# A change to a kernel

A Trainium2 kernel in raw Bass. Each change is traced through the code before it is run; then its result is given, and at the end why.

## The inputs

From the reference program:

~~~python
D_MODEL = 1024
BATCH = 1
SEQ = 512
DEPTH = 1
DEC_BATCH = 8
DEC_SEQ = 1
PAST_LEN = 1024
PAGE_SIZE = 128
D_RNN = D_MODEL
LRU_BLOCKS = 16
LRU_BW = D_RNN // LRU_BLOCKS
CONV_W = 4
LRU_C = 8.0
N_HEADS = 8
HEAD_DIM = 64
N_KV = 2
GROUP = N_HEADS // N_KV
D_Q = N_HEADS * HEAD_DIM
D_KV = N_KV * HEAD_DIM
ROPE_DIM = HEAD_DIM // 4
ROPE_THETA = 500000.0
CMP_LEN = 32
CMP_STRIDE = 16
CMP_HID = 256
SLC_BLOCK = 64
N_SEL = 16
WINDOW = 512
Q_BLOCK = 64
N_EXPERTS = 32
TOP_K = 4
D_FF = D_MODEL
SWIGLU_LIMIT = 7.0
SWIGLU_ALPHA = 1.702
EPS = 1e-6
NEG = -1e30
BIG = 1e30
kernel_name = 'hawk_nsa_moe_step'
~~~

The reference program's inputs, by name, type and shape:

~~~text
x_prompt: float32 [1, 512, 1024]
x_sample: float32 [8, 1, 1024]
page_table: int32 [8, 8]
cache_k_cmp: float32 [1, 80, 128, 2, 64]
cache_v_cmp: float32 [1, 80, 128, 2, 64]
cache_k_slc: float32 [1, 80, 128, 2, 64]
cache_v_slc: float32 [1, 80, 128, 2, 64]
cache_k_win: float32 [1, 8, 512, 2, 64]
cache_v_win: float32 [1, 8, 512, 2, 64]
state_h: float32 [1, 8, 1024]
state_conv: float32 [1, 8, 3, 1024]
g_mix: float32 [1, 1024]
w_in: float32 [1, 1024, 5400]
conv_w: float32 [1, 4, 1024]
conv_b: float32 [1, 1024]
lru_wa: float32 [1, 16, 64, 64]
lru_ba: float32 [1, 16, 64]
lru_wx: float32 [1, 16, 64, 64]
lru_bx: float32 [1, 16, 64]
lru_lambda: float32 [1, 1024]
g_q: float32 [1, 64]
g_k_cmp: float32 [1, 64]
g_k_slc: float32 [1, 64]
g_k_win: float32 [1, 64]
cmp_pos_k: float32 [1, 32, 64]
cmp_w1_k: float32 [1, 32, 64, 256]
cmp_w2_k: float32 [1, 256, 64]
cmp_pos_v: float32 [1, 32, 64]
cmp_w1_v: float32 [1, 32, 64, 256]
cmp_w2_v: float32 [1, 256, 64]
w_proj_a: float32 [1, 1024, 1024]
w_proj_b: float32 [1, 512, 1024]
w_out: float32 [1, 1024, 1024]
g_ffn: float32 [1, 1024]
router_w: float32 [1, 1024, 32]
router_b: float32 [1, 32]
exp_w_up: float32 [1, 32, 1024, 2048]
exp_b_up: float32 [1, 32, 2048]
exp_w_down: float32 [1, 32, 1024, 1024]
exp_b_down: float32 [1, 32, 1024]
~~~

## The kernel

This version passes the check below. Parts that the changes do not touch are left out, as marked.

~~~python
from contextlib import ExitStack
import math
import numpy as np
import concourse.bass as bass
from concourse import mybir
ALU = mybir.AluOpType
ACT = mybir.ActivationFunctionType
AX = mybir.AxisListType.X
# ... lines 9 to 14 stand in the diff
NPR = 512
NSA = 8
NT = NPR + NSA
HN = NT // 2
QT_N = NPR // P
TT = QT_N + 1
# ... lines 21 to 24 left out
HD = 64
NKV = 2
NG = 4
NH = NKV * NG
NROW = NSA * NH
NHN = NH + 3 * NKV
QC = NH * HD
KVC = 6 * NKV * HD
TC = QC + KVC + 3 * NH
LP = 8
NCH = 32
CHS = PAST // 16
CF = 256
WIN = 512
NE = 32
# ... lines 40 to 45 left out
NEG = -1e30
EPS = 1e-6
LIMIT = 7.0
# ... lines 49 to 55 stand in the diff
    def __init__(self, eng, own):
        self.eng, self.own, self.n, self.last = eng, own, {}, None
    def __call__(self, ins, sem=None):
        sem = self.own if sem is None else sem
        self.n[id(sem)] = self.n.get(id(sem), 0) + 1
        ins.then_inc(sem, 1)
        self.last = (sem, self.n[id(sem)])
# ... lines 63 to 71 left out
def build(nc, d):
    ctx = ExitStack()
    with ctx:
        def sb(name, shape, dt=F32):
# ... lines 76 to 86 stand in the diff
        oT = oT_st[:, :].rearrange("p (g t) -> p g t", g=NG)
        ident = sb("ident", [P, P])
        SMALL = 1670
        small = sb("small", [P, SMALL])
        bank = ctx.enter_context(nc.psum_tensor("bank", [P, 8, 512], F32))
# ... lines 92 to 98 left out
        gmix = part(KD)
# ... lines 100 to 117 left out
        lt = part(4 * KD).rearrange("p (x m) -> p x m", x=4)
        ssq = part(TT * NHN).rearrange("p (t h) -> p t h", t=TT)
# ... lines 120 to 136 left out
        NFRONT = j
        eslot = [(NFRONT + c) % NSLOT for c in range(6)]
        ebase = [16 * loads[s] for s in eslot]
# ... lines 140 to 145 left out
        rstd = ring[:, 4 * SLOT + KD * NT:4 * SLOT + KD * NT + NT]
        wtok = slab[:, :].rearrange("p (k n) -> p k n", k=KD)
# ... lines 148 to 150 left out
        Y = slab[:, 12 * NT:20 * NT].rearrange("p (m t) -> p m t", m=KD)
# ... lines 152 to 158 left out
        PT = slab[:, 2048:4096].rearrange("p (b h k) -> p b h k", b=2, h=2)
# ... lines 160 to 183 left out
        kvf = kvraw[:, :, :].rearrange("p t c -> p (t c)")
# ... lines 185 to 205 left out
        posn = qtf[:, 832:832 + RT * NE].rearrange("p (t e) -> p t e", t=RT)
        dst = qtf[:, 992:992 + RT * 4].rearrange("p (t k) -> p t k", t=RT)
        dsti = qtf[:, 1012:1012 + RT * 4].rearrange("p (t k) -> p t k", t=RT)
# ... lines 209 to 241 stand in the diff
        for qt in range(QT_N):
            items.append(("cmp", qt, 0, 0))
            items += [("full", qt, b, g) for b in (1, 2) for g in range(NG)]
            items.append(("out", qt, 0, 0))
        n_full = [sum(x[0] == "full" for x in items[:i + 1]) for i in range(len(items))]
        n_cmp = [sum(x[0] == "cmp" for x in items[:i + 1]) for i in range(len(items))]
# ... lines 248 to 253 stand in the diff
            return P if k < QT_N else NSA
        frees = {"ar0": (S["ar_done"], 4), "ag0": (S["ag_done"], 4), "ar1": (S["ar_done"], 8), "ag1": (S["ag_done"], 8),
                 "xsk": (S["cs_done"], 4), "w1k": (S["cp_done"], 2), "xsv": (S["cs_done"], 8), "w1v": (S["cp_done"], 4),
# ... lines 257 to 261 left out
        before = {}
# ... lines 263 to 269 left out
        def some_pages(eng, dst, pool, signal, first, n):
            with eng.Fori(first // 4, (first + n) // 4) as i:
                rows = [eng.value_load(pagetab[0:1, bass.ds(4 * i + u, 1)].bitcast(I32), min_val=0, max_val=d["n_phys"] - 1)
                        for u in range(4)]
                for u, page in enumerate(rows):
# ... lines 275 to 283 stand in the diff
            def load(name, src):
                slots_free(name)
                sp.dma_start(chunk(name)[:, 0:src.shape[1]], src).then_inc(ring_in[slot_of[name]], 16)
            def load_pages(name, pool, signal, pages=NPAGES):
                slots_free(name)
                some_pages(sp, chunk(name, 2), pool, signal, 0, pages)
# ... lines 290 to 293 left out
            sp.wait_ge(S["page_in"], 16)
            sp.wait_ge(S["rms_free"], 1)
# ... lines 296 to 302 left out
            sp.dma_start(chunk("kwin").rearrange("p (n k) -> p n k", n=NSA), d["k_win"])\
                .then_inc(ring_in[slot_of["kwin"]], 16)
            slots_free("vwin")
            for n in range(NSA):
                sp.dma_start(chunk("vwin")[:, n * WIN:(n + 1) * WIN].rearrange("p (t c) -> p t c", t=4),
                             d["v_win"][n].rearrange("(t p) c -> p t c", p=P)).then_inc(S["vwin_in"], 16)
# ... lines 309 to 319 left out
            def expert_chunk(e, c):
                dst = ring[:, eslot[c] * SLOT:(eslot[c] + 1) * SLOT]
                if c < 4:
                    q = order[c]
                    src = d["w_up"][bass.ds(e * D, D), q * 512:(q + 1) * 512].rearrange("(k p) n -> p k n", p=P)
                    dst = dst.rearrange("p (k n) -> p k n", k=KD)
                else:
                    src = d["w_down"][bass.ds(e * D + (c - 4) * 512, 512), :].rearrange("(f p) n -> p f n", p=P)
                    dst = dst.rearrange("p (f n) -> p f n", f=4)
                sp.dma_start(dst, src).then_inc(ring_in[eslot[c]], 16)
            for c in range(6):
                sp.wait_ge(*frees[owner[eslot[c]]])
                expert_chunk(0, c)
            with sp.Fori(1, NE) as e:
                for c in range(6):
                    sp.wait_ge(S["ring_used"], 6 * e + c - 5)
                    expert_chunk(e, c)
            sp.wait_ge(S["ovf_ready"], 1)
            most = sp.value_load(ovf[0:1, 1:2].bitcast(I32), min_val=0, max_val=NT)
            with sp.If(most > P):
                with sp.Fori(0, NE) as e:
                    for b in range(4):
                        for c in range(6):
                            sp.wait_ge(S["ring_used"], 24 * e + 6 * (NE + b) + c - 5)
                            expert_chunk(e, c)
        @block.tensor
        def _(pe):
            mm = pe.matmul
            def two_halves(pair, lhsT, rhs, first, last):
# ... lines 349 to 359 stand in the diff
                m = fraction(t)
# ... lines 361 to 393 stand in the diff
                    if m % 4 == 0:
# ... lines 395 to 400 stand in the diff
                    r.then_inc(S[done], 1)
                if m >= 1:
                    block_gates(m - 1)
            block_gates(KD - 1)
            def hidden_samples(v):
# ... lines 406 to 413 left out
                pe.wait_ge(ring_in[slot_of[name]], count_of[name])
# ... lines 415 to 471 left out
            def scores(i):
                kind, qt, b, g = items[i]
                if kind == "out":
                    return
                if i >= 2 and items[i - 2][0] == "full":
                    pe.wait_ge(S["att_p"], n_full[i - 2])
                elif i >= 2 and items[i - 2][0] == "cmp":
                    pe.wait_ge(S["att_pc"], n_cmp[i - 2])
# ... lines 480 to 489 left out
                r.then_inc(S["att_s"], 1)
            def turn(i):
                kind, qt, b, g = items[i]
                if kind == "out":
                    pe.wait_ge(S["att_o"], n_v[i])
                elif kind == "full":
                    pe.wait_ge(S["att_p"], n_full[i])
                else:
# ... lines 498 to 505 stand in the diff
                                         ident[:, :])
                elif kind == "cmp":
                    for kv in range(NKV):
                        r = pe.transpose(bank[:, 4, kv * P:(kv + 1) * P], PR[:, i % 2, 0, kv * P:(kv + 1) * P], ident[:, :])
                else:
                    for kv in range(NKV):
                        for t in range(qt + 1):
                            r = pe.transpose(bank[:, 4 + kv, t * P:(t + 1) * P], PR[:, i % 2, kv, t * P:(t + 1) * P],
                                             ident[:, :])
                r.then_inc(S["att_pa"], 1)
            def values(i):
                kind, qt, b, g = items[i]
# ... lines 518 to 525 stand in the diff
                if kind == "cmp":
                    for kv in range(NKV):
                        r = mm(bank[:, o, kv * 256:(kv + 1) * 256], PT[:, i % 2, 0, kv * P:(kv + 1) * P],
# ... lines 529 to 535 left out
                r.then_inc(S["att_pv"], 1)
# ... lines 537 to 550 left out
            pe.wait_ge(S["att_ta"], len(items))
# ... lines 552 to 563 left out
            mm(bank[R, 3, 0:64], rmat[R, :], sw[R, 512:576], start=True, stop=True).then_inc(S["smp_pe"], 1)
# ... lines 565 to 575 left out
            pe.wait_ge(ring_in[slot_of["kwin"]], count_of["kwin"])
# ... lines 577 to 583 left out
            for b, (tiles, vals, dve_at) in enumerate(((NPG, vslc, 4), (4, vwin, 6))):
# ... lines 585 to 593 left out
                else:
                    pe.wait_ge(S["vwin_in"], 16 * NSA)
# ... lines 596 to 601 left out
            pe.transpose(bank[0:HD, 0, 0:NROW], oS[R, :], ident[R, R]).then_inc(S["smp_pe"], 1)
            pe.wait_ge(S["smp_dve"], 9)
            for m in range(KD):
                c = slice((m % 4) * P, (m % 4 + 1) * P)
                for x, (name, done, ks) in enumerate((("ga", "ga_done", KD), ("pa", "pa_done", KD),
# ... lines 607 to 616 left out
                    src = {"pa": Y, "pb": oT}.get(name[:2], xn)
# ... lines 618 to 620 left out
            def out_rows(t):
                if t >= 2:
                    pe.wait_ge(S["xm_ready"], t - 1)
                for h in range(2):
                    w = w8(f"wo{h}")
                    if t == 0:
                        pe.wait_ge(ring_in[slot_of[f"wo{h}"]], count_of[f"wo{h}"])
# ... lines 628 to 657 left out
            def down_biases(t):
# ... lines 659 to 662 left out
                pe.transpose(bank[0:NE, 5, 0:RN], gd[0:RN, :], ident[0:RN, 0:RN]).then_inc(S["gd_turned"], 1)
# ... lines 664 to 681 left out
            def turn_rows(n, par):
                pe.wait_ge(S["xg_in"], 16 * n + 16)
                pe.wait_ge(S["xt_ready"], n + 1)
                for k in range(KD):
                    r = pe.transpose(bank[:, 6 + k // 4, (k % 4) * P:(k % 4 + 1) * P], GX[par][:, k * P:(k + 1) * P], ident[:, :])
                r.then_inc(S["x_turned"], 1)
            def block_of(n, par, following):
                for c in range(4):
                    pe.wait_ge(ring_in[eslot[c]], 16 * n + 16 + ebase[c])
                    if c == 0:
                        pe.wait_ge(S["xt_ready"], n + 2)
                    pe.wait_ge(S["up_read"], 4 * n + c + 1)
                    w = ring[:, eslot[c] * SLOT:(eslot[c] + 1) * SLOT].rearrange("p (k n) -> p k n", k=KD)
                    for f in range(4):
                        for k in range(KD):
                            r = mm(bank[:, c, f * P:(f + 1) * P], w[:, k, f * P:(f + 1) * P], XT[par][:, k, :],
# ... lines 698 to 714 stand in the diff
            pe.wait_ge(S["y0_ready"], RT)
            with pe.Fori(0, NE // 2 - 1) as pair:
                block_of(2 * pair, 0, True)
                block_of(2 * pair + 1, 1, True)
# ... lines 719 to 725 left out
                        turn_rows(4 * e + (NE + b), b % 2)
                        block_of(4 * e + (NE + b), b % 2, False)
        @block.scalar
# ... lines 729 to 742 stand in the diff
                act.wait_ge(S["tok_done"], t + 1)
                fn(qraw[0:m, t, :], bank[0:m, b, :], ACT.Copy)
                fn(kvraw[0:m, t, 0:512], bank[0:m, b + 1, :], ACT.Copy)
# ... lines 746 to 756 stand in the diff
                if m >= 4:
                    act.wait_ge(S["y_ready"], j + 1)
                fn(split(A[:, j, :]), halves(2), ACT.Tanh, scale=0.5, bias=hb[:, 0, m:m + 1]).then_inc(S["th_ready"], 1)
                act.wait_ge(S["i_done"], m + 1)
                fn(split(IX[:, j, :]), halves(3), ACT.Tanh, scale=0.5, bias=hb[:, 1, m:m + 1]).then_inc(S["ti_ready"], 1)
            def decays(g):
# ... lines 763 to 771 left out
                for j in range(4):
                    act.wait_ge(S["gap_ready"], 4 * g + j + 1)
                    fn(V[:, j, :], V[:, j, :], ACT.Sqrt, scale=0.25).then_inc(S["gap_root"], 1)
            act.wait_ge(S["lam_ready"], 2)
            for m in range(KD):
# ... lines 777 to 787 stand in the diff
                    gates_of(m - 1)
                if m == 4:
                    decays(0)
            gates_of(KD - 1)
            decays(1)
            def part_copies(v):
                for u in range(4 * v, 4 * v + 4):
# ... lines 795 to 799 left out
                    fn(p1c[:, u % 2, :], bank[:, 2 * (u % 3) + 1, :], ACT.Copy).then_inc(S["p1_copied"], 1)
            def prompt_parts(v):
                for f in range(2):
# ... lines 803 to 806 left out
                    fn(p1c[:, 0, 0:66], bank[:, 6, 66:132], ACT.Copy).then_inc(S["pp_copied"], 1)
            def gelus(v):
                act.wait_ge(S["ghp_raw"], 2 * v + 2)
                for f in range(2):
# ... lines 811 to 813 left out
                    fn(x, x, ACT.Gelu_apprx_tanh, bias=bias).then_inc(S["gh_gelu"], 1)
# ... lines 815 to 824 left out
            def exponentials(i):
                kind, qt, b, g = items[i]
                if kind == "out":
                    return
                if i >= 2:
                    act.wait_ge(S["att_pa"], i - 1)
                if kind == "cmp":
                    act.wait_ge(S["att_ce"], n_cmp[i])
                    fn(PR[:, i % 2, 0, 0:256], PR[:, i % 2, 0, 0:256], ACT.Exp, scale=SCALE).then_inc(S["att_cs"], 1)
                    return
                act.wait_ge(S["att_max"], n_full[i])
# ... lines 836 to 840 left out
                r.then_inc(S["att_p"], 1)
            def turned(i):
                kind, qt, b, g = items[i]
                act.wait_ge(S["att_pa"], i + 1)
                if kind == "out":
                    fn(oT[:, :, qt * P:(qt + 1) * P], bank[:, 4, :].rearrange("p (g t) -> p g t", g=NG), ACT.Copy)\
                        .then_inc(S["att_ta"], 1)
# ... lines 848 to 861 stand in the diff
                .then_inc(S["smp_act"], 1)
            for b in (1, 2):
                act.wait_ge(S["smp_max"], 1 + b)
                fn(stat[R, 12:13], stat[R, 11:12], ACT.Exp, scale=SCALE, bias=stat[R, 8:9])
                if b == 1:
                    src, out = sw[R, :], sw[R, :]
                else:
                    src, out = bank[R, 7, 1:WIN], sw[R, 1:WIN]
                    act.wait_ge(S["smp_pe"], 6)
                fn(out, src, ACT.Exp, scale=SCALE, bias=stat[R, 8:9], accum_out=stat[R, 9:10]).then_inc(S["smp_act"], 1)
            for m in range(KD):
                for x, done in ((0, "ga_done"), (1, "gb_done")):
# ... lines 874 to 876 left out
                    fn(split(sg[:, x, :]), halves(2 * x), ACT.Tanh, scale=0.5).then_inc(S["sg_ready"], 1)
            for t in range(RT + 2):
# ... lines 879 to 884 left out
                if t < RT:
                    act.wait_ge(S["xm_ready"], t + 1)
                    fn(sq_rows[0:RN, :], xm[0:RN, t % 3, :], ACT.Square, accum_out=stat[0:RN, 0:1]).then_inc(S["ss2"], 1)
                    act.wait_ge(S["ss2"], t + 1)
                    fn(stat[0:RN, 1:2], stat[0:RN, 0:1], ACT.Sqrt, scale=1.0 / D, bias=eps1[0:RN, 0:1]).then_inc(S["rstd2"], 1)
                if t >= 2:
# ... lines 891 to 893 left out
                    fn(gdT[0:NE, 0:RN], bank[0:NE, 5, 0:RN], ACT.Copy).then_inc(S["gd_copied"], 1)
                if 1 <= t <= RT:
                    act.wait_ge(S["ex_in"], t)
                    x = ixf[0:RN, t - 1, :]
                    fn(x, x, ACT.Exp, bias=stat[0:RN, 2:3], accum_out=stat[0:RN, 3:4]).then_inc(S["ex_done"], 1)
            act.sem_inc(S["xt_ready"], 1)
            act.sem_inc(S["y_scaled"], 1)
            def turned_rows(n, par):
                act.wait_ge(S["x_turned"], n + 1)
                fn(XT[par][:, :, :], bank[:, 6:8, :].rearrange("p b (k t) -> p (b k) t", k=4), ACT.Copy)\
                    .then_inc(S["xt_ready"], 1)
            def block_of(n, par, following):
# ... lines 906 to 911 stand in the diff
                fn(YR[par].rearrange("p (b n) -> p b n", b=2), bank[:, 4:6, :], ACT.Copy, scale=entf[par][:, 1:2])\
                    .then_inc(S["y_scaled"], 1)
            turned_rows(0, 0)
            with act.Fori(0, NE // 2 - 1) as pair:
                block_of(2 * pair, 0, True)
# ... lines 917 to 927 left out
        def _(dve):
            v = nc.vector
            mine = Steps(dve, S["dve_steps"])
            def one(ins, sem=None):
# ... lines 932 to 941 stand in the diff
            one(v.tensor_tensor(lt[:, 1, :], lt[:, 1, :], lt[:, 2, :], ALU.mult))
            one(v.tensor_tensor(lt[:, 2, :], lt[:, 1, :], lt[:, 1, :], ALU.mult))
            one(v.memset(lt[:, 3, :], 1.0 / 17))
            for k in range(15, 0, -2):
                one(v.tensor_tensor(lt[:, 3, :], lt[:, 3, :], lt[:, 2, :], ALU.mult))
                one(v.tensor_scalar(lt[:, 3, :], lt[:, 3, :], 1.0 / k, None, ALU.add))
            one(v.tensor_tensor(lt[:, 1, :], lt[:, 1, :], lt[:, 3, :], ALU.mult))
            one(v.tensor_scalar(lt[:, 2, :], lruv[:, :, 7], -1.0, 0.0, ALU.mult, ALU.max))
            one(v.scalar_tensor_tensor(lt[:, 1, :], lt[:, 1, :], 2.0, lt[:, 2, :], ALU.mult, ALU.add))
            one(v.tensor_scalar(c2[:, 0, :], lt[:, 1, :], -4.0, None, ALU.mult))
# ... lines 952 to 964 stand in the diff
                dve.wait_ge(S["tok_copied"], t + 1)
                q = qraw[0:m, t, :].rearrange("p (h c) -> p h c", h=NH)
                kk = kvraw[0:m, t, 0:6 * HD].rearrange("p (h c) -> p h c", h=6)
                mine(v.tensor_tensor(sqt[0:m, 0:NH, :], q, q, ALU.mult))
                one(v.tensor_tensor(sqt[0:m, NH:NHN, :], kk, kk, ALU.mult))
# ... lines 970 to 972 left out
                for x, h0_, h1_ in ((q, 0, NH), (kk, NH, NHN)):
# ... lines 974 to 982 left out
                    mine(v.tensor_tensor(tmp[1], x2, sin, ALU.mult))
                    mine(v.tensor_tensor(tmp[2], x1, sin, ALU.mult))
# ... lines 985 to 996 stand in the diff
                if m >= 2:
                    dve.wait_ge(S["i_done"], m - 1)
                w = [lruv[:, m, k:k + 1] for k in range(8)]
                mine(v.tensor_copy(pconv[:, m, :], xpp[:, b, NPR:NPR + 3]))
                mine(v.tensor_scalar(xc[:, b, 0:NPR], xpp[:, b, 0:NPR], w[0], w[4], ALU.mult, ALU.add))
# ... lines 1002 to 1041 left out
            one(v.tensor_copy(lt[:, 0, 0:1], eps1[:, :]), S["rec_free"])
            def prompt_rows(vv):
                src = kT[:, 0, 0:NPR] if vv == 0 else bank[:, 7, :]
                src = src.rearrange("p (c l two) -> p two l c", c=NCH, l=LP)
# ... lines 1046 to 1073 left out
            for f in range(2):
                for h in range(2):
                    src = ghp[:, 1, f, h * 32:(h + 1) * 32].rearrange("p (o c) -> p o c", o=1).to_broadcast([P, 4, 32])
# ... lines 1077 to 1091 left out
            def maxima(i):
                kind, qt, b, g = items[i]
                if kind == "out":
                    return
                dve.wait_ge(S["att_s"], n_v[i])
                if kind == "cmp":
                    if i >= 2:
                        dve.wait_ge(S["att_pa"], i - 1)
# ... lines 1100 to 1106 left out
                    one(v.tensor_tensor(x, x, mx, ALU.subtract), S["att_ce"])
# ... lines 1108 to 1113 left out
                if i >= 2 and items[i - 2][0] == "full":
                    dve.wait_ge(S["att_p"], n_full[i - 2])
                one(v.tensor_scalar(stat[:, st:st + 2], stat[:, 24:26], -SCALE, None, ALU.mult), S["att_max"])
            def weights(i):
                kind, qt, b, g = items[i]
                if kind == "cmp":
                    dve.wait_ge(S["att_cs"], n_cmp[i])
# ... lines 1121 to 1124 left out
                    one(v.reciprocal(stat[:, 16:24], stat[:, 16:24]))
                    gt = kvraw[:, qt, KVC:KVC + NH].rearrange("p (g v) -> p v g", g=NG)
                    w = stat[:, 16:24].rearrange("p (v g) -> p v g", v=NKV)
                    one(v.tensor_tensor(w, w, gt, ALU.mult))
                    one(v.tensor_tensor(x, x, stat[:, 16:24].rearrange("p (h o) -> p h o", o=1).to_broadcast([P, NH, 32]), ALU.mult),
# ... lines 1130 to 1140 stand in the diff
                    one(v.tensor_tensor(w, w, kvraw[:, qt, c:c + NKV], ALU.mult))
            def outputs(i):
                kind, qt, b, g = items[i]
                if kind == "out":
                    return
                dve.wait_ge(S["att_pv"], n_v[i])
                o = 6 + n_v[i] % 2
                if kind == "cmp":
                    if i:
                        dve.wait_ge(S["att_pa"], i)
# ... lines 1151 to 1170 left out
            dve.wait_ge(S["att_ta"], len(items))
# ... lines 1172 to 1337 left out
            dve.sem_inc(S["up_read"], 4)
            def block_of(n, e, par):
                one_bias = bu2[par]
                v.tensor_copy(one_bias, bup[:, bass.ds(e, 1), :].rearrange("p o c -> p (o c)")).then_inc(S["bias_ready"], 1)
                dve.wait_ge(S["bias_ready"], n + 1)
                for hf in range(2):
                    dve.wait_ge(S["ring_used"], 6 * n + 2 * hf + 1)
# ... lines 1345 to 1348 left out
                    r.then_inc(S["up_read"], 1)
                    dve.wait_ge(S["ring_used"], 6 * n + 2 * hf + 2)
# ... lines 1351 to 1354 left out
                    r.then_inc(S["up_read"], 1)
                    dve.wait_ge(S["up_read"], 4 * n + 2 * hf + 6)
                    v.tensor_scalar(UU[hf], UU[hf], -LIMIT, 1.0, ALU.max, ALU.add).then_inc(S["u_ready"], 1)
                    dve.wait_ge(S["u_ready"], 2 * n + hf + 1)
# ... lines 1359 to 1366 stand in the diff
            dve.wait_ge(S["ovf_ready"], 1)
            most = dve.value_load(ovf[0:1, 1:2].bitcast(I32), min_val=0, max_val=NT)
            with dve.If(most > P):
                with dve.Fori(0, NE) as e:
                    for b in range(4):
                        block_of(4 * e + (NE + b), e, b % 2)
# ... lines 1373 to 1394 stand in the diff
            some_pages(pool, chunk("xsv", 2), d["v_cmp"], S["xsv_in_pool"], NPAGES // 2, NPAGES // 2)
            pool.wait_ge(S["rec_free"], 1)
            pool.wait_ge(S["i_done"], KD)
            dma(w2.rearrange("p v f c -> p (v f c)"), d["w2"]).then_inc(S["w2_in"], 16)
            dma(d["o_h"], hout).then_inc(S["outs_done"], 16)
            dma(d["o_pconv"], pconv).then_inc(S["outs_done"], 16)
            dma(d["o_sconv"], xps).then_inc(S["outs_done"], 16)
            pool.wait_ge(S["ck_copied"], 1)
            dma(smask[0:NROW, :], d["smask"]).then_inc(S["smask_in"], 16)
            pool.wait_ge(S["smp_dve"], 9)
            dma(gffn[:, :], d["g_ffn"]).then_inc(S["router_in"], 16)
            dma(bdn[:, :], d["b_down"]).then_inc(S["router_in"], 16)
            dma(rwt.rearrange("p k e -> p (k e)"), d["router_w"]).then_inc(S["router_in"], 16)
            dma(rcon[:, 0:200], d["rcon"]).then_inc(S["router_in"], 16)
            dma(tokid, d["tokid"]).then_inc(S["router_in"], 16)
            def first_rows_out(t):
                pool.wait_ge(S["y0_ready"], t + 1)
                dma(d["y"][t * RN:(t + 1) * RN, :], xm[0:RN, t % 3, :]).then_inc(y0_out[t % 3], 16)
            pool.wait_ge(S["kv_out"], 16 * (TT + 1))
            for t in range(2):
                dma(xr[0:RN, t, :], d["x_rows"][t * RN:(t + 1) * RN, :]).then_inc(x_rows_in[t], 16)
            pool.wait_ge(S["m_ready"], KD)
            dma(bup.rearrange("p e c -> p (e c)"), d["b_up"]).then_inc(S["bup_in"], 16)
            pool.wait_ge(S["table_in"], 48)
            for t in range(RT + 2):
                if t < RT:
                    pool.wait_ge(S["t_ready"], t + 1)
                    dma(trow[t * RN:(t + 1) * RN, :], tn[0:RN, t % 2, :]).then_inc(t_out[t % 2], 16)
                if t + 2 < RT:
                    dma(xr[0:RN, t % 2, :], d["x_rows"][(t + 2) * RN:(t + 3) * RN, :]).then_inc(x_rows_in[t % 2], 16)
# ... lines 1425 to 1435 left out
            def gather(n, par, row):
                dma(ent[par][:, :], table[bass.ds(row, P), :]).then_inc(S["ent_in"], 16)
                pool.wait_ge(S["ent_in"], 16 * n + 16)
                pool.sem_inc(S["pool_steps"], 1)
                pool.indirect_dma_start(out=GX[par][:, :], out_offset=None, in_=trow[:, :],
                                        in_offset=bass.IndirectOffsetOnAxis(ap=ent[par][:, 0:1].bitcast(U32), axis=0))\
                    .then_inc(S["xg_in"], 16)
            def add_rows(n, par):
                pool.wait_ge(S["y_scaled"], n + 2)
                pool.sem_inc(S["pool_steps"], 1)
                pool.indirect_dma_start(out=d["y"][:, :], out_offset=bass.IndirectOffsetOnAxis(ap=ent[par][:, 0:1].bitcast(U32), axis=0),
                                        in_=YR[par], in_offset=None, compute_op=ALU.add).then_inc(S["y_added"], 16)
                pool.wait_ge(S["y_added"], 16 * n + 16)
# ... lines 1449 to 1466 left out
            pool.wait_ge(S["outs_done"], 16 * 6)
def _constants():
# ... lines 1469 to 1479 left out
    half = HD // 8
# ... lines 1481 to 1505 left out
def _layouts(x):
# ... lines 1507 to 1525 left out
    def cols(a):
# ... lines 1527 to 1540 left out
    small = [c["cmask"], c["rope"], chan(x["g_mix"][0]), flat(lru), flat(h0), flat(conv),
# ... lines 1542 to 1606 left out
~~~

## The check

Each version is built for the chip and then run in the instruction-level simulator with its race detector on. The run must end, and the outputs must be finite and agree with the reference within bounds. A version can fail by a data race, a semaphore race, a deadlock, NaN or inf, wrong values, a read of memory that it has not written, or a refusal by the build. The simulator fills memory that was never written with NaN and refuses most reads of bytes that still belong to an earlier tile.

## Change 1, to the kernel above

~~~diff
--- before.py
+++ after.py
@@ -9,6 +9,7 @@
 F32 = mybir.dt.float32
 I32 = mybir.dt.int32
 U32 = mybir.dt.uint32
+F32R = mybir.dt.float32r
 P = 128
 D = 1024
 KD = D // P
@@ -49,7 +50,6 @@
 ALPHA = 1.702
 SLOT = 4096
 NSLOT = 6
-SMALL_IN = 32
 ROUTER_IN = 80
 VC = 3 * NKV * HD
 class Steps:
@@ -76,11 +76,17 @@
             return ctx.enter_context(nc.sbuf_tensor(name, shape, dt))
         def sem(name):
             return ctx.enter_context(nc.semaphore(name))
-        ring = sb("ring", [P, NSLOT * SLOT])
-        slab = sb("slab", [P, KD * TC])
-        xn = sb("xn", [P, KD, NT])
-        qraw = sb("qraw", [P, TT, QC])
-        kvraw = sb("kvraw", [P, TT, KVC + 3 * NH])
+        def both(name, cols):
+            with nc.sbuf_tensor(name, [P, cols], F32) as plain:
+                pass
+            return plain, ctx.enter_context(nc.sbuf_tensor(name + "_rounded", [P, cols], F32R))
+        ring, ring_r = both("ring", NSLOT * SLOT)
+        slab, slab_r = both("slab", KD * TC)
+        xn_st, xn_r = both("xn", KD * NT)
+        xn = xn_st[:, :].rearrange("p (k t) -> p k t", k=KD)
+        wide, wide_r = both("wide", TT * (QC + KVC + 3 * NH))
+        qraw = wide[:, 0:TT * QC].rearrange("p (t c) -> p t c", t=TT)
+        kvraw = wide[:, TT * QC:].rearrange("p (t c) -> p t c", t=TT)
         qT = sb("qT", [P, NG, NT])
         kT = sb("kT", [P, 3, NT])
         oT_st = sb("oT", [P, NG * NT])
@@ -209,33 +215,37 @@
         pairs = qtf[:, 1032:1032 + RT * 8].rearrange("p (t k x) -> p t k x", t=RT, k=4)
         ohall = xn[:, 0:2, :].rearrange("p k t -> p (k t)")[:, 0:RT * 4 * NE]\
             .rearrange("p (t k e) -> p t k e", t=RT, k=4)
-        bup = xn[:, 2, 0:512].rearrange("p (e c) -> p e c", e=NE)
+        bup = oT_st[:, D:D + 512].rearrange("p (e c) -> p e c", e=NE)
         GX = [slab[:, b * D:(b + 1) * D] for b in (0, 1)]
         XT = [slab[:, (2 + b) * D:(3 + b) * D].rearrange("p (k t) -> p k t", k=KD) for b in (0, 1)]
-        HT = [slab[:, (4 + b) * D:(5 + b) * D].rearrange("p (k t) -> p k t", k=KD) for b in (0, 1)]
+        HH, HL = [slab_r[:, (4 + b) * D:(5 + b) * D].rearrange("p (k t) -> p k t", k=KD) for b in (0, 1)]
+        HHf = slab[:, 4 * D:5 * D]
         YR = [slab[:, (6 + b) * D:(7 + b) * D] for b in (0, 1)]
         AA = [slab[:, 8192 + b * 512:8704 + b * 512] for b in (0, 1)]
         UU = [slab[:, 9216 + b * 512:9728 + b * 512] for b in (0, 1)]
-        SG = [kvf[:, b * 512:(b + 1) * 512] for b in (0, 1)]
-        bu2 = [kvf[:, 1024 + b * 16:1040 + b * 16] for b in (0, 1)]
+        SG = [wide[:, SLOT + b * 512:SLOT + (b + 1) * 512] for b in (0, 1)]
+        bu2 = [wide[:, SLOT + 1024 + b * 16:SLOT + 1040 + b * 16] for b in (0, 1)]
+        WH = [xn_r[:, 0:SLOT], wide_r[:, 0:SLOT]]
+        WHf = [xn_st[:, 0:SLOT], wide[:, 0:SLOT]]
         trow = nc.dram_tensor("token_rows", (NT + P, D), F32).ap()
         table = nc.dram_tensor("slot_table", (NE * SLOTS, 2), I32).ap()
         S = {n: sem(n) for n in """
-            pe_steps act_steps dve_steps pool_steps small_in x_in wtok_in page_in gains_in bd_in
+            pe_steps act_steps dve_steps pool_steps small_in ident_in page_in gains_in bd_in
             x_squared x_summed x_root xn_ready rms_free tok_done tok_copied ss_ready rs_root qk_ready qk_turned qk_dve qk_act
             kv_out ar_done ar_copied ag_done ag_gelu r_done i_done th_ready ti_ready xc_ready decay_ready gap_ready
             gap_root y_ready lam_ready lam_exp gates_t gates_ready
             xsk_in xsv_in xsv_in_pool kslc_in vslc_in w2_in
             cs_done p1_copied gh_raw xp_ready vt_done cp_done pp_copied ghp_raw gh_gelu hrep_ready ck_done ck_copied
-            att_s att_max att_p att_pc att_ce att_cs att_ta att_td att_pa att_pv att_o rec_free vwin_in
+            att_s att_max att_p att_pc att_ce att_cs att_ta att_pa att_pv att_o rec_free vwin_in
             smp_pe smp_dve smp_act smp_max smask_in bias_ready u_ready ua_ready
             ga_done pa_done gb_done pb_done sg_ready m_ready
             wo_done router_in xm_ready ss2 rstd2 t_ready t_turned t_copied lg_done ex_in ex_done gd_ready gd_turned
             gd_copied bd_done y0_ready m4_ready pos_done ent_ready table_in scattered bup_in ovf_ready
-            xg_in ent_in x_turned xt_ready ring_used up_read sig_ready h_ready y_scaled y_added
+            xg_in ent_in x_turned xt_ready ring_used up_read sig_ready h_ready hh_ready hl_ready wh_ready wl_ready y_scaled y_added
             outs_done cache_out""".split()}
         x_rows_in, t_out = ([sem(f"{n}{b}") for b in (0, 1)] for n in ("x_rows_in", "t_out"))
         y0_out = [sem(f"y0_out{b}") for b in range(3)]
+        x_in, wtok_in = ([sem(f"{n}{c}") for c in range(4)] for n in ("x_in", "wtok_in"))
         ring_in = [sem(f"ring_in{i}") for i in range(NSLOT)]
         block = ctx.enter_context(nc.Block())
         items = []
@@ -248,6 +258,10 @@
         n_v = [a + b for a, b in zip(n_full, n_cmp)]
         def halves(pair, n=HN):
             return bank[:, 2 * pair:2 * pair + 2, 0:n]
+        def expert_slot(c):
+            return ring[:, eslot[c] * SLOT:(eslot[c] + 1) * SLOT]
+        def expert_slot_low(c):
+            return ring_r[:, eslot[c] * SLOT:(eslot[c] + 1) * SLOT]
         def split(x):
             return x.rearrange("p (h t) -> p h t", h=2)
         def fraction(k):
@@ -275,9 +289,10 @@
                     eng.dma_start(dst[:, bass.ds((4 * i + u) * P, P)], pool[bass.ds(page * P, P), :]).then_inc(signal, 16)
         @block.sync
         def _(sp):
-            sp.dma_start(xn[:, :, :], d["xT"]).then_inc(S["x_in"], 16)
             for c in range(4):
-                sp.dma_start(wtok[:, 2 * c:2 * c + 2, :], d["w_tok"][:, 2 * c:2 * c + 2, :]).then_inc(S["wtok_in"], 16)
+                sp.dma_start(xn[:, 2 * c:2 * c + 2, :], d["xT"][:, 2 * c:2 * c + 2, :]).then_inc(x_in[c], 16)
+            for c in range(4):
+                sp.dma_start(wtok[:, 2 * c:2 * c + 2, :], d["w_tok"][:, 2 * c:2 * c + 2, :]).then_inc(wtok_in[c], 16)
             def slots_free(name):
                 for other in dict.fromkeys(before[name]):
                     sp.wait_ge(*frees[other])
@@ -349,11 +364,24 @@
                 for h in (0, 1):
                     r = mm(bank[:, 2 * pair + h, 0:HN], lhsT, rhs[:, h * HN:(h + 1) * HN], start=first, stop=last)
                 return r
-            pe.wait_ge(S["small_in"], SMALL_IN)
+            pe.wait_ge(S["small_in"], 16)
             for k in range(KD):
                 pe.wait_ge(S["x_squared"], k + 1)
                 r = two_halves(3, onesm, xsq[:, k, :], k == 0, k == KD - 1)
             r.then_inc(S["x_summed"], 1)
+            def turn_heads(t):
+                pe.wait_ge(S["qk_ready"], t + 1)
+                if t == 0:
+                    pe.wait_ge(S["ident_in"], 16)
+                else:
+                    pe.wait_ge(S["qk_act"], t)
+                    pe.wait_ge(S["qk_dve"], t)
+                m = fraction(t)
+                for c in range(7):
+                    x, b = (qraw, 6) if c < NG else (kvraw, 7)
+                    c %= NG
+                    r = pe.transpose(bank[:, b, c * m:(c + 1) * m], x[0:m, t, c * P:(c + 1) * P], ident[0:m, 0:m])
+                r.then_inc(S["qk_turned"], 1)
             for t in range(TT):
                 if t >= 2:
                     pe.wait_ge(S["tok_copied"], t - 1)
@@ -361,33 +389,26 @@
                 for k in range(KD):
                     if t == 0:
                         pe.wait_ge(S["xn_ready"], k + 1)
-                        pe.wait_ge(S["wtok_in"], 64)
+                        pe.wait_ge(wtok_in[k // 2], 16)
                     for c, (a, b) in enumerate(((0, 512), (512, 1024), (1024, TC))):
                         r = mm(bank[0:m, 3 * (t % 2) + c, 0:b - a], xn[:, k, t * P:t * P + m], wtok[:, k, a:b],
                                start=k == 0, stop=k == KD - 1)
                 r.then_inc(S["tok_done"], 1)
-            for t in range(TT):
-                pe.wait_ge(S["qk_ready"], t + 1)
-                if t == 0:
-                    pe.wait_ge(S["tok_copied"], TT)
-                m = fraction(t)
-                for c in range(7):
-                    src = qraw[0:m, t, c * P:(c + 1) * P] if c < NG else kvraw[0:m, t, (c - NG) * P:(c - NG + 1) * P]
-                    out = bank[:, c, t * P:(t + 1) * P] if t < QT_N else bank[:, 7, c * NSA:(c + 1) * NSA]
-                    r = pe.transpose(out, src, ident[0:m, 0:m])
-            r.then_inc(S["qk_turned"], 1)
+                if t >= 1:
+                    turn_heads(t - 1)
             def block_gates(m):
                 for x, done in ((0, "r_done"), (1, "i_done")):
                     if x == 0:
+                        if m == 0:
+                            pe.wait_ge(S["bd_in"], 16)
+                            pe.wait_ge(S["qk_act"], TT)
+                            pe.wait_ge(S["qk_dve"], TT)
                         pe.wait_ge(S["xc_ready"], m + 1)
                         if m >= 1:
                             pe.wait_ge(S["th_ready"], m)
                     elif m >= 1:
                         pe.wait_ge(S["ti_ready"], m)
                     two_halves(2 + x, bd[:, x, m, :], xc[:, m % 2, :], True, True).then_inc(S[done], 1)
-            pe.wait_ge(S["qk_act"], 1)
-            pe.wait_ge(S["qk_dve"], 1)
-            pe.wait_ge(S["bd_in"], 16)
             for m in range(KD):
                 for name, pair, done, freed in (("ar", 0, "ar_done", "ar_copied"), ("ag", 1, "ag_done", "ag_gelu")):
                     name += str(m // 4)
@@ -395,6 +416,10 @@
                         pe.wait_ge(ring_in[slot_of[name]], count_of[name])
                     if m >= 1:
                         pe.wait_ge(S[freed], m)
+                    elif pair == 0:
+                        pe.wait_ge(S["tok_copied"], TT)
+                    else:
+                        turn_heads(TT - 1)
                     for k in range(KD):
                         r = two_halves(pair, w8(name)[:, k, (m % 4) * P:(m % 4 + 1) * P], xn[:, k, :],
                                        k == 0, k == KD - 1)
@@ -498,8 +523,6 @@
                     pe.wait_ge(S["att_pc"], n_cmp[i])
                 if i >= 1:
                     pe.wait_ge(S["att_ta"], i)
-                    if n_full[i - 1]:
-                        pe.wait_ge(S["att_td"], n_full[i - 1])
                 if kind == "out":
                     for gg in range(NG):
                         r = pe.transpose(bank[:, 4, gg * P:(gg + 1) * P], OA[:, gg, :, :].rearrange("p v e -> p (v e)"),
@@ -518,8 +541,6 @@
                 if kind == "out":
                     return
                 pe.wait_ge(S["att_ta"], i + 1)
-                if n_full[i]:
-                    pe.wait_ge(S["att_td"], n_full[i])
                 if n_v[i] >= 3:
                     pe.wait_ge(S["att_o"], n_v[i] - 2)
                 o = 6 + n_v[i] % 2
@@ -698,17 +719,21 @@
                                    start=k == 0, stop=k == KD - 1)
                     r.then_inc(S["ring_used"], 1)
                 for c in (4, 5):
-                    pe.wait_ge(ring_in[eslot[c]], 16 * n + 16 + ebase[c])
-                    pe.wait_ge(S["h_ready"], 2 * n + c - 3)
+                    pe.wait_ge(S["wl_ready"], 2 * n + c - 3)
+                    pe.wait_ge(S["hl_ready"], 2 * n + c - 3)
                     if c == 4:
                         pe.wait_ge(S["y_scaled"], n + 1)
                     elif following:
                         turn_rows(n + 1, 1 - par)
-                    w = ring[:, eslot[c] * SLOT:(eslot[c] + 1) * SLOT].rearrange("p (f n) -> p f n", f=4)
+                    wl = expert_slot_low(c).rearrange("p (f n) -> p f n", f=4)
+                    wh = WH[c - 4].rearrange("p (f n) -> p f n", f=4)
                     for f in range(4):
+                        k = 4 * (c - 4) + f
                         for h in range(2):
-                            r = mm(bank[:, 4 + h, :], HT[par][:, 4 * (c - 4) + f, :], w[:, f, h * 512:(h + 1) * 512],
-                                   start=c == 4 and f == 0, stop=c == 5 and f == 3)
+                            cols = slice(h * 512, (h + 1) * 512)
+                            for x, (a, w) in enumerate(((HH, wh), (HH, wl), (HL, wh))):
+                                r = mm(bank[:, 4 + h, :], a[:, k, :], w[:, f, cols],
+                                       start=k == 0 and x == 0, stop=k == KD - 1 and x == 2)
                     r.then_inc(S["ring_used"], 1)
             pe.wait_ge(S["xm_ready"], RT)
             turn_rows(0, 0)
@@ -729,14 +754,20 @@
         def _(act):
             fn = act.activation
             mine = Steps(act, S["act_steps"])
-            act.wait_ge(S["small_in"], SMALL_IN)
-            act.wait_ge(S["lam_ready"], 1)
-            fn(lt[:, 1, :], lt[:, 0, :], ACT.Exp, scale=-1.0).then_inc(S["lam_exp"], 1)
-            act.wait_ge(S["x_in"], 16)
+            act.dma_start(small[:, 0:d["small"].shape[1]], d["small"]).then_inc(S["small_in"], 16)
             for k in range(KD):
+                if k % 2 == 0:
+                    act.wait_ge(x_in[k // 2], 16)
                 fn(xsq[:, k, :], xn[:, k, :], ACT.Square).then_inc(S["x_squared"], 1)
             act.wait_ge(S["x_summed"], 1)
+            act.wait_ge(S["lam_ready"], 1)
             fn(split(rstd), halves(3), ACT.Sqrt, scale=1.0 / D, bias=eps1[:, 0:1]).then_inc(S["x_root"], 1)
+            fn(lt[:, 1, :], lt[:, 0, :], ACT.Exp, scale=-1.0).then_inc(S["lam_exp"], 1)
+            def turned_queries(t):
+                act.wait_ge(S["qk_turned"], t + 1)
+                m = fraction(t)
+                fn(qT[:, :, t * P:t * P + m], bank[:, 6, 0:NG * m].rearrange("p (g n) -> p g n", g=NG), ACT.Copy)\
+                    .then_inc(S["qk_act"], 1)
             for t in range(TT):
                 m = fraction(t)
                 b = 3 * (t % 2)
@@ -746,11 +777,8 @@
                 fn(kvraw[0:m, t, 512:792], bank[0:m, b + 2, 0:280], ACT.Copy).then_inc(S["tok_copied"], 1)
                 act.wait_ge(S["ss_ready"], t + 1)
                 fn(rsq[0:m, t, :], ssq[0:m, t, :], ACT.Sqrt, scale=1.0 / HD, bias=eps1[0:m, 0:1]).then_inc(S["rs_root"], 1)
-            act.wait_ge(S["qk_turned"], 1)
-            for g in range(NG):
-                fn(qT[:, g, 0:NPR], bank[:, g, :], ACT.Copy)
-            fn(qT[:, :, NPR:NT], bank[:, 7, 0:NG * NSA].rearrange("p (g n) -> p g n", g=NG), ACT.Copy)\
-                .then_inc(S["qk_act"], 1)
+                if t >= 1:
+                    turned_queries(t - 1)
             def gates_of(m):
                 j = m % 4
                 act.wait_ge(S["r_done"], m + 1)
@@ -777,11 +805,11 @@
                 act.wait_ge(S["ar_done"], m + 1)
                 if m >= 2:
                     act.wait_ge(S["xc_ready"], m - 1)
-                elif m == 0:
-                    act.wait_ge(S["qk_turned"], 1)
                 fn(xpp[:, m % 2, 3:3 + HN], bank[:, 0, 0:HN], ACT.Copy)
                 fn(xpp[:, m % 2, 3 + HN:3 + NPR], bank[:, 1, 0:NPR - HN], ACT.Copy)
                 fn(xps[:, m, :, 3], bank[:, 1, NPR - HN:HN], ACT.Copy).then_inc(S["ar_copied"], 1)
+                if m == 0:
+                    turned_queries(TT - 1)
                 act.wait_ge(S["ag_done"], m + 1)
                 fn(split(Y[:, m, :]), halves(1), ACT.Gelu_apprx_tanh).then_inc(S["ag_gelu"], 1)
                 if m >= 1:
@@ -848,14 +876,17 @@
                     return
                 if i >= 2:
                     act.wait_ge(S["att_pv"], n_v[i - 2])
-                n = 256 if kind == "cmp" else (qt + 1) * P
-                fn(PT[:, i % 2, 0, 0:n], bank[:, 4, 0:n], ACT.Copy).then_inc(S["att_ta"], 1)
+                if kind == "cmp":
+                    fn(PT[:, i % 2, 0, 0:256], bank[:, 4, 0:256], ACT.Copy).then_inc(S["att_ta"], 1)
+                else:
+                    n = (qt + 1) * P
+                    fn(PT[:, i % 2, :, 0:n], bank[:, 4:6, 0:n], ACT.Copy).then_inc(S["att_ta"], 1)
             act.wait_ge(S["ck_copied"], 1)
             exponentials(0)
             for i in range(len(items)):
+                turned(i)
                 if i + 1 < len(items):
                     exponentials(i + 1)
-                turned(i)
             R = slice(0, NROW)
             act.wait_ge(S["smp_max"], 1)
             fn(sw[R, 0:512], sw[R, 0:512], ACT.Exp, scale=SCALE, bias=stat[R, 8:9], accum_out=stat[R, 9:10])\
@@ -906,6 +937,15 @@
                 for hf in range(2):
                     act.wait_ge(S["up_read"], 4 * n + 2 * hf + 5)
                     fn(SG[hf], AA[hf], ACT.Sigmoid, scale=ALPHA).then_inc(S["sig_ready"], 1)
+                    if hf == 0:
+                        act.wait_ge(ring_in[eslot[4]], 16 * n + 16 + ebase[4])
+                        fn(WH[0], expert_slot(4), ACT.Copy).then_inc(S["wh_ready"], 1)
+                    act.wait_ge(S["h_ready"], 2 * n + hf + 1)
+                    fn(HH[:, 4 * hf:4 * hf + 4, :].rearrange("p f t -> p (f t)"), UU[hf], ACT.Copy)\
+                        .then_inc(S["hh_ready"], 1)
+                    if hf == 0:
+                        act.wait_ge(ring_in[eslot[5]], 16 * n + 16 + ebase[5])
+                        fn(WH[1], expert_slot(5), ACT.Copy).then_inc(S["wh_ready"], 1)
                 if following:
                     turned_rows(n + 1, 1 - par)
                 act.wait_ge(S["ring_used"], 6 * n + 6)
@@ -932,10 +972,17 @@
                 mine(ins, sem)
                 mine.settle()
             one(v.memset(eps1[:, :], EPS))
-            dve.wait_ge(S["small_in"], SMALL_IN)
+            dve.wait_ge(S["small_in"], 16)
             one(v.tensor_scalar(lt[:, 0, :], lruv[:, :, 7], -1.0, None, ALU.mult))
             one(v.tensor_tensor(lt[:, 0, :], lt[:, 0, :], lruv[:, :, 7], ALU.max))
             v.tensor_scalar(negc[:, :, :], cmask[:, :, :], 1.0, -NEG, ALU.subtract, ALU.mult).then_inc(S["lam_ready"], 1)
+            dve.wait_ge(S["x_root"], 1)
+            one(v.reciprocal(rstd, rstd))
+            for k in range(KD):
+                v.scalar_tensor_tensor(xn[:, k, :], xn[:, k, :], gmix[:, k:k + 1], rstd, ALU.mult, ALU.mult)\
+                    .then_inc(S["xn_ready"], 1)
+            dve.wait_ge(S["xn_ready"], KD)
+            one(v.memset(ssq[:, 0, 0:1], 0.0), S["rms_free"])
             dve.wait_ge(S["lam_exp"], 1)
             one(v.tensor_scalar(lt[:, 2, :], lt[:, 1, :], 2.0, None, ALU.add))
             one(v.reciprocal(lt[:, 2, :], lt[:, 2, :]))
@@ -952,13 +999,11 @@
             one(v.tensor_scalar(c2[:, 1, :], lt[:, 1, :], 4.0, None, ALU.mult))
             v.tensor_scalar(hb[:, :, :], lruv[:, :, 5:7].rearrange("p m x -> p x m"), 0.5, None, ALU.mult)\
                 .then_inc(S["lam_ready"], 1)
-            dve.wait_ge(S["x_root"], 1)
-            one(v.reciprocal(rstd, rstd))
-            for k in range(KD):
-                v.scalar_tensor_tensor(xn[:, k, :], xn[:, k, :], gmix[:, k:k + 1], rstd, ALU.mult, ALU.mult)\
-                    .then_inc(S["xn_ready"], 1)
-            dve.wait_ge(S["xn_ready"], KD)
-            one(v.memset(ssq[:, 0, 0:1], 0.0), S["rms_free"])
+            def turned_keys(t):
+                dve.wait_ge(S["qk_turned"], t + 1)
+                m = fraction(t)
+                v.tensor_copy(kT[:, :, t * P:t * P + m], bank[:, 7, 0:3 * m].rearrange("p (b n) -> p b n", b=3))\
+                    .then_inc(S["qk_dve"], 1)
             dve.wait_ge(S["gains_in"], 16)
             for t in range(TT):
                 m = fraction(t)
@@ -985,12 +1030,9 @@
                     one(v.tensor_tensor(tmp[3], x2, cos, ALU.mult))
                     mine(v.tensor_tensor(x1, tmp[0], tmp[1], ALU.subtract))
                     one(v.tensor_tensor(x2, tmp[2], tmp[3], ALU.add), S["qk_ready"] if nh == 6 else None)
-            dve.wait_ge(S["qk_turned"], 1)
-            for b in range(3):
-                v.tensor_copy(kT[:, b, 0:NPR], bank[:, NG + b, :])
-            dve.wait_ge(S["qk_act"], 1)
-            v.tensor_copy(kT[:, :, NPR:NT], bank[:, 7, NG * NSA:7 * NSA].rearrange("p (b n) -> p b n", b=3))\
-                .then_inc(S["qk_dve"], 1)
+                if t >= 1:
+                    turned_keys(t - 1)
+            turned_keys(TT - 1)
             def convolve(m):
                 b = m % 2
                 dve.wait_ge(S["ar_copied"], m + 1)
@@ -1130,11 +1172,7 @@
                         S["att_pc"])
                 elif kind == "full":
                     st = 4 * (i % 2)
-                    dve.wait_ge(S["att_pa"], i + 1)
-                    if i >= 2:
-                        dve.wait_ge(S["att_pv"], n_v[i - 2])
-                    n = (qt + 1) * P
-                    v.tensor_copy(PT[:, i % 2, 1, 0:n], bank[:, 5, 0:n]).then_inc(S["att_td"], 1)
+                    dve.wait_ge(S["att_p"], n_full[i])
                     one(v.reciprocal(stat[:, 26 + 2 * (i % 2):28 + 2 * (i % 2)], stat[:, st + 2:st + 4]))
                     c = KVC + b * NH + g * NKV
                     w = stat[:, 26 + 2 * (i % 2):28 + 2 * (i % 2)]
@@ -1359,8 +1397,15 @@
                     v.tensor_tensor(UU[hf], UU[hf], AA[hf], ALU.mult).then_inc(S["ua_ready"], 1)
                     dve.wait_ge(S["ua_ready"], 2 * n + hf + 1)
                     dve.wait_ge(S["sig_ready"], 2 * n + hf + 1)
-                    v.tensor_tensor(HT[par][:, 4 * hf:4 * hf + 4, :].rearrange("p f t -> p (f t)"), UU[hf], SG[hf], ALU.mult)\
-                        .then_inc(S["h_ready"], 1)
+                    v.tensor_tensor(UU[hf], UU[hf], SG[hf], ALU.mult).then_inc(S["h_ready"], 1)
+                    dve.wait_ge(S["hh_ready"], 2 * n + hf + 1)
+                    half = slice(4 * hf, 4 * hf + 4)
+                    v.tensor_tensor(HL[:, half, :].rearrange("p f t -> p (f t)"), UU[hf],
+                                    HHf[:, hf * 512:(hf + 1) * 512], ALU.subtract).then_inc(S["hl_ready"], 1)
+                    if hf == 0:
+                        for c in (4, 5):
+                            dve.wait_ge(S["wh_ready"], 2 * n + c - 3)
+                            v.tensor_tensor(expert_slot_low(c), expert_slot(c), WHf[c - 4], ALU.subtract).then_inc(S["wl_ready"], 1)
             with dve.Fori(0, NE // 2) as pair:
                 block_of(2 * pair, 2 * pair, 0)
                 block_of(2 * pair + 1, 2 * pair + 1, 1)
@@ -1373,22 +1418,21 @@
         @block.gpsimd
         def _(pool):
             dma = pool.dma_start
-            dma(small[:, 0:d["small"].shape[1]], d["small"]).then_inc(S["small_in"], 16)
-            dma(ident[:, :], d["ident"]).then_inc(S["small_in"], 16)
+            dma(ident[:, :], d["ident"]).then_inc(S["ident_in"], 16)
             dma(pagetab[0:1, :].bitcast(I32), d["pages"]).then_inc(S["page_in"], 16)
             dma(gain.rearrange("p h c -> p (h c)"), d["gains"]).then_inc(S["gains_in"], 16)
-            dma(table, d["table0"]).then_inc(S["table_in"], 16)
-            dma(trow[NT:NT + P, :], d["zeros"]).then_inc(S["table_in"], 16)
-            dma(d["y"][NT:NT + P, :], d["zeros"]).then_inc(S["table_in"], 16)
-            dma(d["o_kwin"][:, :, 0:WIN - 1], d["k_win"][:, :, 1:WIN]).then_inc(S["outs_done"], 16)
-            dma(d["o_vwin"][:, 0:WIN - 1, :], d["v_win"][:, 1:WIN, :]).then_inc(S["outs_done"], 16)
             pool.wait_ge(S["qk_ready"], TT)
             dma(oT_st[:, 0:2 * KD * P], d["blockw"]).then_inc(S["bd_in"], 16)
             for t in range(TT):
                 m = fraction(t)
                 dma(d["o_kv"][t * P:t * P + m, :], kvraw[0:m, t, 0:KVC]).then_inc(S["kv_out"], 16)
             dma(d["o_vwin"][:, WIN - 1, :], kvraw[0:NSA, QT_N, VC + 2 * P:VC + 3 * P]).then_inc(S["kv_out"], 16)
-            pool.wait_ge(S["qk_dve"], 1)
+            dma(table, d["table0"]).then_inc(S["table_in"], 16)
+            dma(trow[NT:NT + P, :], d["zeros"]).then_inc(S["table_in"], 16)
+            dma(d["y"][NT:NT + P, :], d["zeros"]).then_inc(S["table_in"], 16)
+            dma(d["o_kwin"][:, :, 0:WIN - 1], d["k_win"][:, :, 1:WIN]).then_inc(S["outs_done"], 16)
+            dma(d["o_vwin"][:, 0:WIN - 1, :], d["v_win"][:, 1:WIN, :]).then_inc(S["outs_done"], 16)
+            pool.wait_ge(S["qk_dve"], TT)
             dma(d["o_kwin"][:, :, WIN - 1], kT[:, 2, NPR:NT], allow_slow_non_contiguous=True).then_inc(S["outs_done"], 16)
             for other in dict.fromkeys(before["xsv"]):
                 pool.wait_ge(*frees[other])
~~~

### Trace

1. The hunks in order.
- F32R is added and `SMALL_IN` removed.
- `both` makes F32 and F32R handles for `ring`, `slab`, `xn` and the new `wide` (`qraw` plus `kvraw`).
- `bup` moves to `oT_st[:, D:D+512]`. `HT` becomes single `HH`/`HL`. `SG` and `bu2` move to `wide`. `WH` sits on `xn` and `wide`.
- Semaphores `ident_in`, `hh_ready`, `hl_ready`, `wh_ready`, `wl_ready`, `x_in[4]` and `wtok_in[4]` are new; `att_td` goes.
- PE turns heads per `t` into banks 6 and 7. Act and DVE copy them per `t`.
- In attention, Act copies banks 4:6 and turns before the next exponential.
- In the expert block, three float32r matmuls replace each fp32 one for w_down.
- Startup order on Act and DVE changes, and the pool DMAs are reordered.

2. Aliases and shapes. `both` leaves the `plain` context, then enters the rounded one with equal size, so the same freed range serves both if allocation is stack-like. `wide` has 5*(512+768+24)=6520 columns. `qraw` takes 2560 and `kvraw` the remaining 3960=5*792. `xn` has 8*520=4160, so `xn_r[:, 0:4096]` fits. `SG` and `bu2` end at 4096+1056=5152, inside 6520. `HH` is slab 4096:5120 and `HL` 5120:6144, clear of `YR` (6144:8192), `AA` and `UU`. Total space is unchanged.

3. Startup. Can Act read `xn` or `eps1` early? Act waits `x_in[k // 2]` at k=0,2,4,6, matching the two-row chunks. Its Sqrt follows `act.wait_ge(S["lam_ready"], 1)`, incremented after the settled `eps1` memset. Act then does Exp and `lam_exp`. DVE waits `x_root` before `lam_exp`, the same order, so no cycle forms. DVE overwrites `xn` only after `x_root`, which follows all squares through `x_summed`. `gmix` is covered by `small_in` at 16, now one DMA. PE's `onesm` has its definition left out; PE waits `small_in` and then `x_squared`.

4. Token loop. PE goes tok0 (banks 0-2), tok1 (3-5), turn 0 (6,7), tok2, turn 1, up to tok4, turn 3. Bank 6 takes 4*128=512 columns and bank 7 takes 384. With c=4,5,6 the `x, b` choice precedes `c %= NG`, giving key columns 0,1,2. Turn 0 waits `qk_ready` 1, which comes after Act's Sqrt read of banks 6 and 7. Turn 1 waits `qk_act` 1 and `qk_dve` 1. Act supplies the first after tok copy 1 and `rs_root` 2; DVE supplies the second after `qk_ready` 2. Neither depends on turn 1. The wait `wtok_in[k // 2]` matches its chunks.

5. The last turn. At m=0 PE waits `tok_copied` 5, does ar into banks 0,1, then `turn_heads(4)` waits `qk_ready` 5, `qk_act` 4, `qk_dve` 4. Act has done `turned_queries(3)` at t=4, copies ar, then `turned_queries(4)`. DVE does `turned_keys(4)` before `convolve`. `block_gates(0)` runs at m=1 and waits `qk_act` 5 and `qk_dve` 5 before writing banks 4-7, and `bd_in`, which the pool issues after `qk_ready` 5. No cycle, and each bank is read out before reuse.

6. Could early writes hit rope scratch? Act now writes `qT` while DVE still uses `sqt` and `tmp` for later t, and `xpp` may be written before `qk_ready` 5. The placements of `sqt`, `tmp` and `xpp` are left out. The pool loads `oT_st[:, 0:2048]` only after `qk_ready` TT, which fits scratch placed in `oT`. No printed line puts it in `qT`, so this stays open.

7. Attention, with `att_td` gone. Act's full branch copies both halves of banks 4:6 and increments `att_ta`. `values(i)` waits `att_ta` i+1 and `turn(i)` waits `att_ta` i, so `PT` and both banks are covered. Reuse of `PT` is guarded by Act's `att_pv` n_v[i-2]. DVE's `weights` reads exponent sums after `att_p` n_full[i], the increment of their producer. Can turning first on Act lock? `turned(0)` needs `att_pc`, which needs `att_cs` from `exponentials(0)`, already issued. For a middle full item, `att_pa` i+1 needs `att_p` n_full[i], issued in the preceding trip. For an out item it needs `att_o`, through values of i-1 and `att_ta` i, also past. `scores(i+1)` looks back only to i-1. The driving PE and DVE loops are left out, but none of the printed waits reaches forward to `exponentials(i+1)`.

8. Expert block, n=0. Act: SG[0], wait `ring_in[eslot[4]]`, WH[0] (`wh_ready` 1), wait `h_ready` 1, HH first half (`hh_ready` 1), wait slot 5, WH[1] (`wh_ready` 2). DVE: `h_ready` 1, wait `hh_ready` 1, HL half, wait `wh_ready` 1 and 2, both low parts (`wl_ready` 2), then hf=1. PE has meanwhile run c=0..3 with no need of these. For c=4 it waits `wl_ready` 1 and `hl_ready` 1; for c=5, values 2 and 2. `hl_ready` implies `hh_ready`, and `wl_ready` implies `wh_ready`. For middle n the numbers shift by 2n. The overflow blocks continue at n=32, where all counts equal 64.

9. Reuse of single buffers. Act ends block n with `ring_used` 6n+6, so block n+1's HH and WH writes follow all PE reads. DVE's HL write follows `hh_ready` of n+1, ordered the same way. DVE reads of `HHf` and `WHf` precede `hl_ready` and `wl_ready`, which PE waited on. SP refills slot 4 after `ring_used` 6e-1, the c=4 group of the block before, and slot 5 after 6e. `UU[hf]` is read by Act before `hh_ready`, which DVE waits.

10. Arithmetic and legality. The product is HH·WH + HH·WL + HL·WH; only low times low is dropped. Both operands of every matmul are F32R and each was written through an F32R handle by Act or DVE, including `expert_slot_low`, subtracted in place element for element. Start holds only at k=0, x=0 per bank and stop at k=7, x=2. The two h groups use banks 4 and 5, so under the Trainium skill's bank × quadrant rule for clearing bits they do not disturb each other. N=512 fits one bank.

11. Does WH overwrite live data? `bup` left `xn`, and `SG` and `bu2` left kvf 0:1536. `ohall` is routing data. Whether `ent`, `ovf` or router rows lie in `wide[:, 0:4096]`, or something live in `oT_st[:, 1024:1536]`, is in left-out lines. `bup` is loaded after `m_ready` KD, when the final oT matmuls are done.

12. Pool. `outs_done` still gets 6 DMAs, `kv_out` 6 and `table_in` 3. `ident_in` is waited before the first transpose.

13. Forecast: a pass. The riskiest new access is Act's write of WH over `xn` and `wide` with DVE's in-place low part. PE's `wl_ready`/`hl_ready` waits and Act's `ring_used` 6n+6 close its ordering. The remaining doubt lies in hidden placements.

Verdict before the run: it passes the check (chance of passing: 78 in 100).

### Result

The version read memory that it had not written, or went out of bounds.

~~~text
RuntimeError: Attempt to read data for sbuf tensor slab (id: 8) accessed memory that's potentially conflicting with
  - slab_rounded (line 82, 
~~~

## Trying a fix

The message, cut after "line 82,", says that a read through `slab` (id 8) met bytes held by `slab_rounded`. `both` lays two tensors over one range; early plain reads of `xn` by Act passed, so the overlap alone is harmless, and the last writer's handle likely decides. `slab_r` is written only through `HH` and `HL`. Act writes `HH`, slab columns 4096 to 5119, and raises `hh_ready`; DVE then reads those columns through `HHf = slab[:, 4 * D:5 * D]`. That line sets it off. `WHf` repeats the slip on `xn_st` and `wide` after Act writes `WH`. A repair must read each rounded copy through its writing handle, viewed as F32. Plain-written `UU` and `expert_slot` stay. Changing the two view definitions keeps the float32r writes that the matmuls need.

~~~diff
--- before.py
+++ after.py
@@ -220,5 +220,5 @@
         XT = [slab[:, (2 + b) * D:(3 + b) * D].rearrange("p (k t) -> p k t", k=KD) for b in (0, 1)]
         HH, HL = [slab_r[:, (4 + b) * D:(5 + b) * D].rearrange("p (k t) -> p k t", k=KD) for b in (0, 1)]
-        HHf = slab[:, 4 * D:5 * D]
+        HHf = slab_r[:, 4 * D:5 * D].bitcast(F32)
         YR = [slab[:, (6 + b) * D:(7 + b) * D] for b in (0, 1)]
         AA = [slab[:, 8192 + b * 512:8704 + b * 512] for b in (0, 1)]
@@ -227,5 +227,5 @@
         bu2 = [wide[:, SLOT + 1024 + b * 16:SLOT + 1040 + b * 16] for b in (0, 1)]
         WH = [xn_r[:, 0:SLOT], wide_r[:, 0:SLOT]]
-        WHf = [xn_st[:, 0:SLOT], wide[:, 0:SLOT]]
+        WHf = [x.bitcast(F32) for x in WH]
         trow = nc.dram_tensor("token_rows", (NT + P, D), F32).ap()
         table = nc.dram_tensor("slot_table", (NE * SLOTS, 2), I32).ap()
~~~

DVE now reads `HH` and `WH` through the tensors that Act wrote, at the same columns and as F32, so ownership and subtraction agree. No wait, count or space total changes. `expert_slot` is still read plain after its plain DMA and before its low part replaces it. The risk is a live table hidden under `WH` in `wide` or `xn`, or a refusal of the in-place write across the two ring handles. A pass is likelier. Chance of passing: 77 in 100.

The patched version passed the check.

The run confirms that reading `HH` and `WH` through the written tensors satisfies the check, and that no hidden table under `WH` was read wrongly in it. It tests both lines together, so the need for the `WHf` line is not shown alone. The patch gives up nothing of the change and adds no order. DVE reads the same bytes as before, so it only quiets the check; the patched version was not run on a chip.

## Why change 1 failed

The deciding rule is one of the simulator: bytes last written through one tensor may not, in most reads, be read through another that overlaps it. It rests on the message, on the check's statement about bytes that belong to an earlier tile, and on the passing run. Before the change `HT`, its writer and its reader all used `slab`.

A chip would see the same address ordered by the same semaphore, so the code shows a checker objection only. The repair satisfies the check; no printed line shows a hardware fault that it would cure.

The trace in hindsight. Step 2 was right that both handles cover one range, but it stopped at addresses and did not ask whether the check lets a read through one handle follow a write through the other. Step 9 then passed "DVE reads of `HHf` and `WHf`" on ordering alone, and step 10 checked the handle of matmul operands but not of DVE's subtract inputs. None asked under which name the bytes that `HHf` and `WHf` read had last been written. The pass that step 13 forecast was therefore false.

Comparing the last writer's name with the reader's separates the uses. `expert_slot(c)` reads `ring` after SP's DMA wrote `ring`, and PE reads `expert_slot_low(c)` after DVE wrote `ring_r`. Among the printed uses of the expert block, `HHf` and `WHf` cross over; the patched version reads both through the written tensors.

Step 13 placed the doubt in hidden placements, while the fault stood in printed definitions. Step 11 also gave the range that `SG` and `bu2` left as kvf 0:1536; the removed lines show 0:1056, which has no bearing on the failure. The recounted semaphore values in steps 8 and 9 hold: 6e-1 and 6e for the refills, 2n+1 and 2n+2 for the low parts.

To carry over. Where a change lays two tensors over the same bytes, list for each read the tensor name of the last write to those bytes. In this simulator most reads through the other name are refused even when semaphores order them, while a `bitcast` of the written tensor is accepted.
